# A change to a kernel

A Trainium2 kernel in Tile for eight cores. Each change is traced through the code before it is run; then its result is given, and at the end why.

## The inputs

From the reference program:

~~~python
D_MODEL = 1024
BATCH = 1
SEQ = 1024
DEPTH = 1
HEAD_DIM = 64
FOX_HEADS = 8
FOX_WIDTH = FOX_HEADS * HEAD_DIM
DIFF_HEADS = 4
DIFF_QK_DIM = 64
DIFF_V_DIM = 2 * DIFF_QK_DIM
DIFF_WIDTH = DIFF_HEADS * DIFF_V_DIM
MIX_WIDTH = FOX_WIDTH + DIFF_WIDTH
D_FF = ((8 * D_MODEL + 767) // 768) * 256
BLOCK_Q = 128
EPS = 1e-6
NEG_INF = -1e30
SPLIT_SIZES = (
    FOX_WIDTH,
    FOX_WIDTH,
    FOX_WIDTH,
    FOX_HEADS,
    2 * DIFF_HEADS * DIFF_QK_DIM,
    2 * DIFF_HEADS * DIFF_QK_DIM,
    DIFF_WIDTH,
)
IN_WIDTH = sum(SPLIT_SIZES)
MIX_WIDTH_2 = D_MODEL
POOL_WIDTH = MIX_WIDTH_2 // 2
POOL_WINDOWS = (2, 4, 8, 16)
N_POOL_GROUPS = len(POOL_WINDOWS)
POOL_GROUP = POOL_WIDTH // N_POOL_GROUPS
NA_WIDTH = MIX_WIDTH_2 - POOL_WIDTH
NA_HEAD_DIM = 64
NA_HEADS = NA_WIDTH // NA_HEAD_DIM
GRID_W = 64
WIN_ROWS = 8
WIN_COLS = 16
COL_BLOCK = 16
COL_BAND = 2 * WIN_COLS
N_COL_BLOCKS = GRID_W // COL_BLOCK
D_FF_2 = 4 * D_MODEL
IN_WIDTH_2 = POOL_WIDTH + 3 * NA_WIDTH
def setup_float32(seed=0):
    out = dict(first_inputs(seed))
    for name, value in second_inputs(seed + 1).items():
        if name != "x":
            out[name + "_2"] = value
    return out
def setup_float32(seed=0):
    import zlib
    import numpy as np
    out = dict(_drawn_inputs(seed))
    spreads = {}
    factors = {'lambda_k1': 3.017,
     'lambda_q2': 3.182,
     'diff_norm_g': 4.685,
     'ffn_norm_g': 4.048,
     'norm_mix_g_2': 4.786,
     'norm_mlp_g_2': 3.349,
     'final_g_2': 2.875}
    for name, (base, spread) in spreads.items():
        noise = np.random.default_rng([zlib.crc32(name.encode()), seed]).standard_normal(out[name].shape)
        drawn = base * np.exp(spread * noise) if base else spread * noise
        out[name] = __import__('jax').numpy.asarray(drawn.astype(out[name].dtype))
    for name, factor in factors.items():
        out[name] = (out[name] * factor).astype(out[name].dtype)
    return out
def setup_inputs():
    return {k: jnp.asarray(v).astype(jnp.bfloat16) for k, v in setup_float32(0).items()}
~~~

## The kernel

This version passes the check below. Parts that the changes do not touch are left out, as marked.

~~~python
import concourse.bass as bass
from concourse import mybir
from concourse.kernels.custom_comms.mesh import tile_mesh_allgather_device, tile_mesh_alltoall_device
F32 = mybir.dt.float32
BF = mybir.dt.bfloat16
FH = mybir.dt.float16
AF = mybir.ActivationFunctionType
ALU = mybir.AluOpType
AX = mybir.AxisListType
G = [list(range(8))]
C8 = ("core_a", "core_b", "hbm")
EPS = 1e-6
NEG = -1e30
def input_shard_spec():
    return {
        "b_forget": (None, C8),
        "w_gate": (None, None, C8),
        "w_up": (None, None, C8),
        "w_down": (None, C8, None),
        "rpb_2": (None, C8, None, None),
        "w_up_2": (None, None, C8),
        "w_down_2": (None, C8, None),
    }
def kernel(tc, ins, outs):
    nc = tc.nc
    with (
        tc.sbuf_pool(name="cst", bufs=1) as cst,
        tc.sbuf_pool(name="wts", bufs=1) as wts,
        tc.sbuf_pool(name="big", bufs=1) as big,
        tc.sbuf_pool(name="wk", bufs=3) as wk,
        tc.psum_pool(name="ps", bufs=6) as psp,
        tc.psum_pool(name="tp", bufs=2) as tpp,
        tc.tile_pool(name="dr", bufs=1, space=bass.MemoryType.DRAM) as drp,
    ):
        _body(tc, nc, ins, outs, cst, wts, big, wk, psp, tpp, drp)
def _body(tc, nc, ins, outs, cst, wts, big, wk, psp, tpp, drp):
    def after(b, a):
        tc.add_manual_dep(b.ins, a.ins.name, mybir.DependencyInfo(mybir.DependencyClass.NoSync, mybir.DependencyReason.DATA), reason="order")
        return b
    def chain(*xs_):
        for a, b in zip(xs_, xs_[1:]):
            after(b, a)
        return xs_[-1]
    class InOrder:
        def __init__(self, eng):
            self.eng, self.on, self.last = eng, True, None
        def order(self, on):
            self.on, self.last = on, None
        def __getattr__(self, name):
            f = getattr(self.eng, name)
            def g(*a, **k):
                r = f(*a, **k)
                if self.on:
                    if self.last is not None:
                        after(r, self.last)
                    self.last = r
                return r
            return g
    V, A, P, T, S = nc.vector, nc.scalar, nc.gpsimd, InOrder(nc.tensor), nc.sync
    V = InOrder(V)
    V.order(False)
    def ps():
        return psp.tile([128, 512], F32, name="ps")
    def tpb(dt=FH):
        return tpp.tile([128, 1024], dt, name="tp")
    def tpf():
        return tpp.tile([128, 512], F32, name="tp")
    late = []
    A.preload_act_table_set("natural_log_exp_and_others")
    def col(name, ap, k):
        t_ = cst.tile([128, k], BF, name=name)
        (S if late else A).dma_start(out=t_[:], in_=ap.rearrange("(k p) -> p k", p=128))
        f_ = cst.tile([128, k], F32, name=name + "f")
        late.append(lambda: P.tensor_copy(f_[:], t_[:]))
        return f_
    def bcast(name, ap, n, eng=A):
        t_ = cst.tile([128, n], BF, name=name)
        eng.dma_start(out=t_[:], in_=ap.rearrange("(o n) -> o n", o=1).broadcast_to([128, n]))
        return t_
    x_d = ins["x"][0]
    xa = wts.tile([128, 8192], BF, name="xa")
    xs = [xa[:, t * 1024:(t + 1) * 1024] for t in range(8)]
    def load_x(ts_):
        for t in ts_:
            S.dma_start(out=xs[t], in_=x_d[t * 128:(t + 1) * 128, :])
    load_x(range(4))
    zw = cst.tile([128, 512], BF, name="zw")
    V.memset(zw[:], 0.0)
    def warm(n):
        p_ = ps()
        for _ in range(n):
            T.matmul(p_[:], lhsT=zw[:, 0:128], rhs=zw[:], start=True, stop=True)
    warm(5)
    ident = cst.tile([128, 128], BF, name="ident")
    identh = cst.tile([128, 128], FH, name="identh")
    identf = cst.tile([128, 128], F32, name="identf")
    onesb = cst.tile([128, 128], BF, name="onesb")
    onesf = cst.tile([128, 128], F32, name="onesf")
    epst = cst.tile([128, 1], F32, name="epst")
    P.memset(onesb[:], 1.0)
    P.affine_select(out=ident[:], in_=onesb[:], pattern=[[1, 128]], compare_op=ALU.is_equal, fill=0.0, base=0, channel_multiplier=-1)
    P.memset(onesf[:], 1.0)
    P.memset(epst[:], EPS)
    eps2 = cst.tile([128, 1], F32, name="eps2")
    P.memset(eps2[:], EPS * EPS)
    P.affine_select(out=identf[:], in_=onesf[:], pattern=[[1, 128]], compare_op=ALU.is_equal, fill=0.0, base=0, channel_multiplier=-1)
    g_mix = col("g_mix", ins["mix_norm_g"][0], 8)
    sp = S.partition_id()
    w_in = ins["w_in"][0].rearrange("(k p) n -> p k n", p=128)
    W0 = wts.tile([128, 3072], BF, name="W0")
# ... lines 111 to 114 left out
    WF = wts.tile([128, 8, 64], BF, name="WF")
    WD = wts.tile([128, 8, 128], BF, name="WD")
    WL = wts.tile([128, 8, 1], BF, name="WL")
# ... lines 118 to 122 left out
    WA = wts.tile([128, 8, 256], FH, name="WA")
    WV = wts.tile([128, 8, 193], FH, name="WV")
# ... lines 125 to 127 left out
    mhalf = cst.tile([128, 4], F32, name="mhalf")
    P.memset(mhalf[:], -0.5)
    trif = cst.tile([128, 128], F32, name="trif")
    P.affine_select(out=trif[:], in_=onesf[:], pattern=[[1, 128]], compare_op=ALU.is_ge, fill=0.0, base=0, channel_multiplier=-1)
    cmask = cst.tile([128, 128], BF, name="cmask")
    zb = cst.tile([128, 128], BF, name="zb")
    P.memset(zb[:], 0.0)
    P.affine_select(out=cmask[:], in_=zb[:], pattern=[[-1, 128]], compare_op=ALU.is_ge, fill=NEG, base=0, channel_multiplier=1)
    tab = cst.tile([128, 8, 2], F32, name="tab")
# ... lines 137 to 140 left out
    my = cst.tile([128, 2], F32, name="my")
    P.tensor_copy(my[:], tab[:, bass.ds(pp, 1), :].rearrange("p a b -> p (a b)"))
    vp = V.partition_id()
    hT = big.tile([128, 8, 1024], BF, name="hT")
    junk = wk.tile([128, 1024], BF, name="junk", bufs=1)
    ss8 = cst.tile([128, 8], F32, name="ss8")
    r8 = cst.tile([128, 8], F32, name="r8")
    rb = big.tile([128, 1024], F32, name="rb")
    def rsq(a_, name):
        l = wk.tile([128, a_.shape[1]], F32, name=name + "l", bufs=2)
        r = wk.tile([128, a_.shape[1]], F32, name=name, bufs=2)
        A.activation(out=l[:], in_=a_, func=AF.Ln, bias=epst[:, 0:1])
        A.activation(out=r[:], in_=l[:], func=AF.Exp, scale=-0.5)
        return r
    def pow_half(a_, n, name):
        r = wk.tile([128, n], F32, name=name, bufs=4)
        P.tensor_tensor(out=r[:], in0=a_, in1=mhalf[:, 0:n], op=ALU.pow)
        return r
    dv, ac = [], []
# ... lines 160 to 172 left out
    def sq_(t):
        ac.append(A.activation(out=junk[:], in_=xs[t], func=AF.Square, scale=1.0 / 32, accum_out=ss8[:, t:t + 1]))
    def rms(hf):
        c4 = slice(hf * 4, hf * 4 + 4)
        cs = slice(hf * 512, hf * 512 + 512)
        l = wk.tile([128, 4], F32, name="l8", bufs=2)
        ac.append(A.activation(out=l[:], in_=ss8[:, c4], func=AF.Ln, bias=epst[:, 0:1]))
        ac.append(A.activation(out=r8[:, c4], in_=l[:], func=AF.Exp, scale=-0.5))
        pb = ps()
        for j in range(4):
            t = hf * 4 + j
            T.matmul(pb[:, j * 128:(j + 1) * 128], lhsT=r8[:, t:t + 1].broadcast_to([128, 128]), rhs=identf[:], start=True, stop=True)
        ac.append(A.copy(rb[:, cs], pb[:]))
    qf = big.tile([128, 1024], FH, name="qf")
    kf = big.tile([128, 1024], FH, name="kf")
    qd = big.tile([128, 1024], FH, name="qd")
    kd = big.tile([128, 1024], FH, name="kd")
    vt = big.tile([128, 8, 194], FH, name="vt")
    z = big.tile([128, 8], F32, name="z")
    Ekd = big.tile([128, 8, 8], FH, name="Ekd")
# ... lines 193 to 195 left out
    Ekf = big.tile([128, 8, 8], FH, name="Ekf")
    P.tensor_copy(Ekf[:], Ekd[:])
    Ekn = big.tile([128, 8, 8], FH, name="Ekn")
    P.tensor_copy(Ekn[:], Ekd[:])
    pos = cst.tile([128, 8, 2], F32, name="pos")
    P.iota(pos[:, :, 0], pattern=[[128, 8]], base=0, channel_multiplier=0, allow_small_or_imprecise_dtypes=True)
    P.iota(pos[:, :, 1], pattern=[[0, 8]], base=0, channel_multiplier=1, allow_small_or_imprecise_dtypes=True)
    V.tensor_scalar(Ekd[:, :, 0:2], pos[:], my[:, 0:1], 1.0 / 64, op0=ALU.mult, op1=ALU.mult)
    def k_extras(E, kT, lo):
        pt = tpb()
        for t in range(8):
            T.transpose(pt[lo:lo + 8, t * 128:(t + 1) * 128], E[:, t, :], identh[:])
        for i in range(2):
            A.copy(kT[lo:lo + 8, i * 512:i * 512 + 512], pt[lo:lo + 8, i * 512:i * 512 + 512])
    def proj_qk(hf, qk):
        cs = slice(hf * 512, hf * 512 + 512)
        for wo, (a, b), sc in (((0, (qf, qd), 0.125), (128, (kf, kd), 1.0))[qk],):
            p_ = ps()
            for k in range(8):
                T.matmul(p_[:], lhsT=WA[:, k, wo:wo + 128], rhs=hT[:, k, cs], start=(k == 0), stop=(k == 7))
        def evac():
            for o_, lo in ((b, 64), (a, 0)):
                dv.append(V.scalar_tensor_tensor(out=o_[lo:lo + 64, cs], in0=p_[lo:lo + 64, :], scalar=sc, in1=rb[lo:lo + 64, cs], op0=ALU.mult, op1=ALU.mult))
        return evac
    def proj_v(ts_):
        for t in ts_:
            p_ = ps()
            for k in range(8):
                T.matmul(p_[:, 0:193], lhsT=hT[:, k, t * 128:(t + 1) * 128], rhs=WV[:, k, :], start=(k == 0), stop=(k == 7))
            A.activation(out=vt[:, t, 1:193], in_=p_[:, 0:192], func=AF.Copy, scale=r8[:, t:t + 1])
            V.scalar_tensor_tensor(out=z[:, t:t + 1], in0=p_[:, 192:193], scalar=r8[:, t:t + 1], in1=bfg[:], op0=ALU.mult, op1=ALU.add)
# ... lines 227 to 242 left out
    dv.append(V.tensor_tensor(out=WV[:, :, 0:64], in0=WF[:], in1=g_mix[:].unsqueeze(2).broadcast_to([128, 8, 64]), op=ALU.mult))
    dv.append(V.tensor_tensor(out=WV[:, :, 192:193], in0=WL[:], in1=g_mix[:].unsqueeze(2), op=ALU.mult))
# ... lines 245 to 257 left out
    Wo = wts.tile([128, 8, 1024], BF, name="Wo")
    S.dma_start(out=Wo[:], in_=ins["w_out"][0].rearrange("(k p) n -> p k n", p=128))
    Wgu = wts.tile([128, 16 * 352], BF, name="Wgu")
# ... lines 261 to 264 left out
    FT = (128, 128, 96)
    Wd = wts.tile([128, 3, 1024], BF, name="Wd")
    for i, n in enumerate(FT):
        S.dma_start(out=Wd[0:n, i, :], in_=ins["w_down"][0][i * 128:i * 128 + n, :])
    w_in2 = ins["w_in_2"][0].rearrange("(k p) n -> p k n", p=128)
    W2 = wts.tile([128, 8, 256], BF, name="W2")
    for o, c in ((0, 512), (64, 1024), (128, 1536), (192, 0)):
        S.dma_start(out=W2[:, :, o:o + 64], in_=w_in2[:, :, bass.ds(sp * 64 + c, 64)])
    Wo2 = wts.tile([128, 8, 1024], BF, name="Wo2")
    S.dma_start(out=Wo2[:], in_=ins["w_out_2"][0].rearrange("(k p) n -> p k n", p=128))
    Wp = wts.tile([128, 4, 128], BF, name="Wp")
    S.dma_start(out=Wp[:], in_=ins["w_pool_2"][0].rearrange("g c d -> c g d"))
    Wu2 = wts.tile([128, 8, 512], BF, name="Wu2")
    S.dma_start(out=Wu2[:], in_=ins["w_up_2"][0].rearrange("(k p) n -> p k n", p=128))
    Wd2 = wts.tile([128, 4, 1024], BF, name="Wd2")
    S.dma_start(out=Wd2[:], in_=ins["w_down_2"][0].rearrange("(k p) n -> p k n", p=128))
    g_ffn = col("g_ffn", ins["ffn_norm_g"][0], 8)
    g_dif = col("g_dif", ins["diff_norm_g"][0], 1)
    g_mix2 = col("g_mix2", ins["norm_mix_g_2"][0], 8)
    g_mlp2 = col("g_mlp2", ins["norm_mlp_g_2"][0], 8)
    psc = col("psc", ins["pool_scale_2"][0], 4)
    g_fin = col("g_fin", ins["final_norm_g"], 8)
    gfin2 = bcast("gfin2", ins["final_g_2"], 1024, S)
    gd8 = cst.tile([128, 1], F32, name="gd8")
    ggm = cst.tile([128, 8], F32, name="ggm")
    late.append(lambda: P.tensor_tensor(out=ggm[:], in0=g_fin[:], in1=g_mix2[:], op=ALU.mult))
    gsq = cst.tile([128, 8, 128], BF, name="gsq")
    gs8 = cst.tile([128, 8], F32, name="gs8")
    late.append(lambda: P.tensor_tensor(out=gs8[:], in0=g_fin[:], in1=g_fin[:], op=ALU.mult))
    late.append(lambda: P.tensor_scalar(gs8[:], gs8[:], EPS, None, op0=ALU.add))
    late.append(lambda: P.tensor_copy(gsq[:], gs8[:].unsqueeze(2).broadcast_to([128, 8, 128])))
    late.append(lambda: P.tensor_scalar(gd8[:], g_dif[:], 0.8, None, op0=ALU.mult))
    e12 = cst.tile([128, 2], F32, name="e12")
    for i in range(2):
        V.scalar_tensor_tensor(out=junk[:, 0:64], in0=lams[2 * i][:], scalar=1.0, in1=lams[2 * i + 1][:], op0=ALU.mult, op1=ALU.mult, accum_out=e12[:, i:i + 1])
    A.activation(out=e12[:], in_=e12[:], func=AF.Exp)
    nlam = cst.tile([128, 1], F32, name="nlam")
    V.tensor_tensor(out=nlam[:], in0=e12[:, 1:2], in1=e12[:, 0:1], op=ALU.subtract)
    V.tensor_scalar(nlam[:], nlam[:], -0.2, None, op0=ALU.add)
    def decay():
        az = wk.tile([128, 8], F32, name="az")
        V.scalar_tensor_tensor(out=az[:], in0=z[:], scalar=-1.0, in1=z[:], op0=ALU.mult, op1=ALU.max)
        A.activation(out=az[:], in_=az[:], func=AF.Exp, scale=-1.0)
        A.activation(out=az[:], in_=az[:], func=AF.Ln, bias=1.0)
        lf = wk.tile([128, 8], F32, name="lf")
        V.scalar_tensor_tensor(out=lf[:], in0=z[:], scalar=0.0, in1=az[:], op0=ALU.min, op1=ALU.subtract)
        inc = wk.tile([128, 8], F32, name="inc")
        V.tensor_tensor_scan(out=inc[:], data0=onesf[:, 0:8], data1=lf[:], initial=0.0, op0=ALU.mult, op1=ALU.add)
        V.tensor_tensor(out=inc[:], in0=inc[:], in1=lf[:], op=ALU.subtract)
        dec.append((lf, inc))
    def decay2():
        lf, inc = dec[0]
        pc = tpf()
        T.matmul(pc[:, 0:8], lhsT=trif[:], rhs=lf[:], start=True, stop=False)
        T.matmul(pc[:, 0:8], lhsT=onesf[:], rhs=inc[:], start=False, stop=True)
        r1 = wk.tile([128, 8], F32, name="r1", bufs=1)
        A.activation(out=r1[:], in_=pc[:, 0:8], func=AF.Copy, scale=-1.0 / 64)
        P.tensor_copy(Ekf[:, :, 0], r1[:])
        P.tensor_tensor(out=r1[:], in0=r1[:], in1=Ekf[:, :, 0], op=ALU.subtract)
        P.tensor_copy(Ekf[:, :, 1], r1[:])
        P.tensor_tensor(out=r1[:], in0=r1[:], in1=Ekf[:, :, 1], op=ALU.subtract)
        P.tensor_copy(Ekf[:, :, 2], r1[:])
    dec = []
    class Unit:
        def __init__(self, t, kts, qT, kT, rows, lo, Eq, bias_qk, bias_kq, vap, dv, lcol, out_ap):
            self.__dict__.update(locals())
            self.qs = slice(t * 128, (t + 1) * 128)
            self.ch = [kts[i:i + 4] for i in range(0, len(kts), 4)]
        def scores(self):
            nm = wk.tile([128, 1], F32, name="nm", bufs=4)
            mx = wk.tile([128, 2], F32, name="mx", bufs=4) if len(self.ch) > 1 else None
            for ci, c in enumerate(self.ch):
                p_ = ps()
                w = len(c) * 128
                b = self.bias_qk(c)
                T.matmul(p_[:, 0:w], lhsT=self.qT[self.rows, self.qs], rhs=self.kT[self.rows, c[0] * 128:c[0] * 128 + w], start=True, stop=(b is None))
                if b is not None:
                    off, bap, wid = b
                    T.matmul(p_[:, off:off + wid], lhsT=ident[:], rhs=bap, start=False, stop=True)
                if mx is None:
                    V.tensor_reduce(out=nm[:], in_=p_[:, 0:w], axis=AX.X, op=ALU.max, negate=True)
                else:
                    V.tensor_reduce(out=mx[:, ci:ci + 1], in_=p_[:, 0:w], axis=AX.X, op=ALU.max)
            if mx is not None:
                V.tensor_reduce(out=nm[:], in_=mx[:], axis=AX.X, op=ALU.max, negate=True)
            E = self.Eq[:, self.t, :]
            P.tensor_copy(E[:, 3:4], nm[:])
            self.anchor = P.tensor_tensor(out=E[:, 4:5], in0=nm[:], in1=E[:, 3:4], op=ALU.subtract).ins
        def maxima(self):
            lo = self.lo
            pt = tpb(BF)
            T.transpose(pt[lo:lo + 8, 0:128], self.Eq[:, self.t, :], ident[:])
            self.i_max = V.tensor_scalar(self.qT[lo:lo + 8, self.qs], pt[lo:lo + 8, 0:128], 1.0 / 64, None, op0=ALU.mult).ins
        def probs(self):
            self.PT = wk.tile([128, 1024], FH, name="PT", bufs=3)
            for ci, c in enumerate(self.ch):
                p_ = ps()
                for j, kt in enumerate(c):
                    b = self.bias_kq(kt)
                    o_ = p_[:, j * 128:(j + 1) * 128]
                    T.matmul(o_, lhsT=self.kT[self.rows, kt * 128:(kt + 1) * 128], rhs=self.qT[self.rows, self.qs], start=True, stop=(b is None))
                    if b is not None:
                        T.matmul(o_, lhsT=b, rhs=ident[:], start=False, stop=True)
                w = len(c) * 128
                self.i_exp = A.activation(out=self.PT[:, ci * 512:ci * 512 + w], in_=p_[:, 0:w], func=AF.Exp).ins
        def values(self):
            po = tpf()
            n = len(self.kts)
            dv = self.dv
            for i, kt in enumerate(self.kts):
                T.matmul(po[:, 0:dv + 1], lhsT=self.PT[:, i * 128:(i + 1) * 128], rhs=self.vap(kt), start=(i == 0), stop=(i == n - 1))
            rl = wk.tile([128, 1], F32, name="rl", bufs=4)
            V.reciprocal(rl[:], po[:, self.lcol:self.lcol + 1])
            o0 = 1 if self.lcol == 0 else 0
            A.activation(out=self.out_ap, in_=po[:, o0:o0 + dv], func=AF.Copy, scale=rl[:, 0:1])
    def attend(units, hooks, mid, dummies):
        n = len(units)
        for i in range(n + 5):
            for f in hooks.get(i, ()):
                f()
            if i < n:
                units[i].scores()
            if 0 <= i - 2 < n:
                units[i - 2].maxima()
            for f in mid.get(i, ()):
                f()
            if i in dummies:
                warm(dummies[i])
            if 0 <= i - 3 < n:
                units[i - 3].probs()
            if 0 <= i - 4 < n:
                units[i - 4].values()
    def new_Eq(name):
        Eq = big.tile([128, 8, 8], BF, name=name)
        P.memset(Eq[:], 0.0)
        P.memset(Eq[:, :, 0:3], 4096.0)
        return Eq
    def causal_qk(t):
        return lambda c: ((t - c[0]) * 128, cmask[:], 128) if c[-1] == t else None
    def causal_kq(t):
        return lambda kt: cmask[:] if kt == t else None
    def tables():
        zf = cst.tile([64, 19 * 96], BF, name="zf")
        P.memset(zf[:], 0.0)
        Qd = drp.tile([64 * 19 * 96], BF, name="Qd")
        qt = Qd[:]
        S.dma_start(out=qt.rearrange("(q f) -> q f", q=64), in_=zf[:])
        rp = ins["rpb_2"][0][0]
        S.dma_start(
            out=bass.AP(tensor=qt.tensor, offset=qt.offset + 2 * 96 + 1, ap=[[19 * 96 + 1, 64], [96, 15], [1, 31]]),
            in_=rp.unsqueeze(0).broadcast_to([64, 15, 31]),
        )
        TB = cst.tile([128, 18, 64], BF, name="TB")
        q3 = qt.rearrange("(q s f) -> q s f", q=64, f=96)
        for i in range(2):
            S.dma_start(out=TB[i * 64:(i + 1) * 64, :, :], in_=q3[:, 1 - i:19 - i, 16:80])
        c0 = cst.tile([128, 1], F32, name="c0")
        for i in range(2):
            P.iota(c0[i * 64:(i + 1) * 64, :], pattern=[[0, 1]], base=-8, channel_multiplier=1, allow_small_or_imprecise_dtypes=True)
        P.tensor_scalar(c0[:], c0[:], 0.0, 48.0, op0=ALU.max, op1=ALU.min)
        kc = cst.tile([128, 64], F32, name="kc")
        P.iota(kc[:], pattern=[[1, 64]], base=0, channel_multiplier=0, allow_small_or_imprecise_dtypes=True)
        P.tensor_scalar(kc[:], kc[:], c0[:, 0:1], None, op0=ALU.subtract)
        ok = cst.tile([128, 64], F32, name="ok")
        P.tensor_scalar(ok[:], kc[:], 0.0, None, op0=ALU.is_ge)
        P.tensor_scalar(kc[:], kc[:], 15.0, None, op0=ALU.is_le)
        P.tensor_tensor(out=ok[:], in0=ok[:], in1=kc[:], op=ALU.mult)
        ng = cst.tile([128, 64], F32, name="ng")
        P.tensor_scalar(ng[:], ok[:], 1.0, -NEG, op0=ALU.subtract, op1=ALU.mult)
        P.tensor_tensor(out=TB[:], in0=TB[:], in1=ok[:].unsqueeze(1).broadcast_to([128, 18, 64]), op=ALU.mult)
        P.tensor_tensor(out=TB[:], in0=TB[:], in1=ng[:].unsqueeze(1).broadcast_to([128, 18, 64]), op=ALU.add)
        rm = cst.tile([128, 18], F32, name="rm")
        P.memset(rm[:], NEG)
        for i in range(2):
            P.memset(rm[i * 64:(i + 1) * 64, 4 + i:12 + i], 0.0)
        TI = cst.tile([128, 18, 64], BF, name="TI")
        P.tensor_tensor(out=TI[:], in0=TB[:], in1=rm[:].unsqueeze(2).broadcast_to([128, 18, 64]), op=ALU.add)
        dd = cst.tile([128, 3, 128], F32, name="dd")
        P.iota(dd[:], pattern=[[128, 3], [-1, 128]], base=-128, channel_multiplier=1, allow_small_or_imprecise_dtypes=True)
        nh_ = cst.tile([128, 2], F32, name="nh_")
        P.tensor_scalar(nh_[:, 0:1], my[:, 1:2], -1.0, None, op0=ALU.mult)
        b1 = cst.tile([128, 3, 128], F32, name="b1")
        P.tensor_scalar(b1[:], dd[:], nh_[:, 0:1], None, op0=ALU.is_ge)
        P.tensor_scalar(dd[:], dd[:], my[:, 1:2], None, op0=ALU.is_lt)
        BM = cst.tile([128, 3, 128], BF, name="BM")
        P.tensor_tensor(out=BM[:], in0=b1[:], in1=dd[:], op=ALU.mult)
        tk = cst.tile([128, 8], F32, name="tk")
        P.iota(tk[:], pattern=[[128, 8]], base=0, channel_multiplier=1, allow_small_or_imprecise_dtypes=True)
        th = cst.tile([128, 8], F32, name="th")
        P.tensor_scalar(th[:], tk[:], my[:, 1:2], 1024.0, op0=ALU.add, op1=ALU.min)
        P.tensor_scalar(tk[:], tk[:], my[:, 1:2], 0.0, op0=ALU.subtract, op1=ALU.max)
        rc = cst.tile([128, 8], F32, name="rc")
        V.tensor_tensor(out=rc[:], in0=th[:], in1=tk[:], op=ALU.subtract)
        V.reciprocal(rc[:], rc[:])
        qn = big.tile([128, 1024], FH, name="qn")
        kn = big.tile([128, 1024], FH, name="kn")
        P.memset(qn[64:72, :], 64.0)
        vu = big.tile([128, 8, 129], FH, name="vu")
        P.memset(vu[:, :, 0:1], 1.0)
        Eqn = new_Eq("Eqn")
        return zf, TB, TI, BM, rc, qn, kn, vu, Eqn
    sD = big.tile([128, 8, 128], FH, name="sD")
    sF = big.tile([128, 8, 64], FH, name="sF")
    Eqd, Eqf = new_Eq("Eqd"), new_Eq("Eqf")
    rD = big.tile([128, 8, 128], FH, name="rD")
    rF = big.tile([128, 8, 64], FH, name="rF")
    units = [Unit(t, list(range(t + 1)), qd, kd, slice(0, 128), 0, Eqd, causal_qk(t), causal_kq(t), lambda kt: vt[:, kt, 65:194], 128, 128, sD[:, t, :]) for t in range(8)]
    units += [Unit(t, list(range(t + 1)), qf, kf, slice(0, 72), 64, Eqf, causal_qk(t), causal_kq(t), lambda kt: vt[:, kt, 0:65], 64, 0, sF[:, t, :]) for t in range(8)]
    df = big.tile([128, 4, 128], F32, name="df")
    dn = big.tile([128, 4, 128], FH, name="dn")
    mT = big.tile([128, 8, 128], FH, name="mT")
    x1T = rb[:].rearrange("p (k j) -> p k j", k=8)
    x2 = big.tile([128, 1024], F32, name="x2")
    x2T = x2[:].rearrange("p (k j) -> p k j", k=8)
    y = big.tile([128, 1024], F32, name="y")
    yT = y[:].rearrange("p (k j) -> p k j", k=8)
    own = big.tile([128, 4, 256], FH, name="own")
    on1 = cst.tile([128, 128], BF, name="on1")
    late.append(lambda: P.memset(on1[:], 1.0))
    def heads_T(r_, k0):
        pt = tpb()
        f_ = r_.rearrange("p a b -> p (a b)")
        for i in range(4):
            T.transpose(pt[:, i * 128:(i + 1) * 128], f_[:, i * 128:(i + 1) * 128], identh[:])
        o_ = mT[:, k0:k0 + 4, :].rearrange("p a b -> p (a b)")
        A.copy(o_[:, 0:256], pt[:, 0:256])
        V.tensor_copy(o_[:, 256:512], pt[:, 256:512])
    def out_proj(W, ks, base, out, tail=None):
        pp_ = [ps(), ps()]
        for hh in range(2):
            for f in range(4):
                ft = hh * 4 + f
                for i, k in enumerate(ks):
                    T.matmul(pp_[hh][:, f * 128:(f + 1) * 128], lhsT=W[:, k, ft * 128:(ft + 1) * 128], rhs=mT[:, k, :], start=(i == 0), stop=(i == 3))
        for f0, nf in ((0, 4), (4, 2), (6, 2)):
            o = (f0 % 4) * 128
            V.tensor_tensor(out=out[:, f0:f0 + nf, :], in0=pp_[f0 // 4][:, o:o + nf * 128].rearrange("p (a b) -> p a b", b=128), in1=base(f0, nf), op=ALU.add)
            if tail is not None:
                tail(f0, nf)
    def sq_sum(xT, accs):
        def go(f0, nf):
            sq = wk.tile([128, 512], BF, name="sq", bufs=2)
            A.activation(out=sq[:, 0:nf * 128], in_=xT[:, f0:f0 + nf, :].rearrange("p a b -> p (a b)"), func=AF.Square)
            for w, acc in accs:
                for f in range(nf):
                    T.matmul(acc[:, 0:128], lhsT=w(f0 + f), rhs=sq[:, f * 128:(f + 1) * 128], start=(f0 + f == 0), stop=(f0 + f == 7))
        return go
    def rs_b(acc, bias, name):
        l = wk.tile([128, 128], F32, name="rsl", bufs=1)
        r = wk.tile([128, 128], F32, name=name, bufs=1)
        A.activation(out=l[:], in_=acc, func=AF.Ln, scale=1.0 / 1024, bias=bias)
        A.activation(out=r[:], in_=l[:], func=AF.Exp, scale=-0.5)
        return r
    def gather(xT, r, g, parts):
        warm(8)
        for k in range(8):
            V.scalar_tensor_tensor(out=own[:, k // 2, (k % 2) * 128:(k % 2) * 128 + 128], in0=xT[:, k, :], scalar=g[:, k:k + 1], in1=r[:], op0=ALU.mult, op1=ALU.mult)
        with tc.collective(replica_groups=G, shared_outs=list(parts), sems=4) as cc:
            for i in range(4):
                inc = cc.remote_dma_broadcast_einops(parts[i], own[:, i, :], remote_sem=cc.sems[i], repeat="R p f -> S p R f")
            for i in range(4):
                cc.wait_inc(cc.sems[i], inc, acquire=[parts[i]])
    def diff_a():
        rD4 = rD[:].rearrange("p (h c) d -> p h c d", c=2)
        P.tensor_scalar(df[:], rD4[:, :, 1, :], nlam[:, 0:1], None, op0=ALU.mult)
        P.tensor_tensor(out=df[:], in0=df[:], in1=rD4[:, :, 0, :], op=ALU.add)
    def diff_s():
        ss4 = wk.tile([128, 4], F32, name="ss4", bufs=1)
        for h in range(4):
            V.scalar_tensor_tensor(out=junk[:, 0:128], in0=df[:, h, :], scalar=1.0 / 128, in1=df[:, h, :], op0=ALU.mult, op1=ALU.mult, accum_out=ss4[:, h:h + 1])
        dec.append(rsq(ss4[:], "r4"))
    def diff_n():
        r4 = dec[-1]
        V.tensor_tensor(out=dn[:], in0=df[:], in1=r4[:].unsqueeze(2).broadcast_to([128, 4, 128]), op=ALU.mult)
    def diff_t():
        pt = tpb()
        for i in range(4):
            T.transpose(pt[:, i * 128:(i + 1) * 128], dn[:, i, :], identh[:])
        V.tensor_scalar(mT[:, 4:8, :].rearrange("p a b -> p (a b)"), pt[:, 0:512], gd8[:, 0:1], None, op0=ALU.mult)
    def diff_b():
        out_proj(Wo, (4, 5, 6, 7), lambda f, n: hT[:, f:f + n, bass.ds(vp * 128, 128)], x2T)
    def lates():
        with tc.issue_after(units[4].anchor):
            for f in late:
                f()
    attend(units, {
        0: [lambda: proj_v(range(3))],
        1: [lambda: proj_v(range(3, 6))],
        2: [lambda: proj_v((6, 7))],
        3: [decay],
        5: [decay2, lates],
        7: [lambda: k_extras(Ekf, kf, 64)],
        12: [lambda: tile_mesh_alltoall_device(tc, rD[:], sD[:], replica_groups=G)],
        14: [diff_a],
        17: [lambda: V.order(True)],
    }, {17: [diff_s], 18: [diff_n], 19: [diff_t]}, {i: 1 + (i > 15) for i in range(10, 20)})
    tile_mesh_alltoall_device(tc, rF[:], sF[:], replica_groups=G)
    diff_b()
    heads_T(rF[:], 0)
    acc = tpf()
    out_proj(Wo, (0, 1, 2, 3), lambda f, n: x2T[:, f:f + n, :], x1T, sq_sum(x1T, [(lambda f: on1[:], acc)]))
    hTf = hT[:].rearrange("p a b -> p (a b)")
    ag = [hTf.bitcast(FH)[:, i * 2048:(i + 1) * 2048].rearrange("p (a b) -> p a b", a=8) for i in range(4)]
    r = rs_b(acc[:, 0:128], epst[:, 0:1], "rT")
    tc.keep_in_program_order(A.preload_act_table_set("silu_and_others"))
    gather(x1T, r, g_ffn, ag)
    V.order(False)
    dum = cst.tile([128, 1], F32, name="dum")
    anchor = P.tensor_copy(dum[:], own[:, 3, 255:256]).ins
    def sumsq(x_, s_):
        A.activation(out=junk[:, 0:x_.shape[1]], in_=x_, func=AF.Square, scale=1.0 / 32, accum_out=s_)
    def plus(s_, n, name):
        a_ = wk.tile([128, 1], F32, name=name, bufs=4)
        V.tensor_reduce(out=a_[:], in_=s_, axis=AX.X, op=ALU.add)
        return a_
    def hrhs(parts, k, hf):
        return parts[k // 2][:, hf * 4:hf * 4 + 4, (k % 2) * 128:(k % 2) * 128 + 128]
    def htok(parts, k, t):
        return parts[k // 2][:, t, (k % 2) * 128:(k % 2) * 128 + 128]
    aT = W0[:, 0:3072].bitcast(FH).rearrange("p (i n) -> p i n", i=3)
    for hf in range(2):
        cs = slice(hf * 512, hf * 512 + 512)
        acc = []
        for i, n in enumerate(FT):
            acc.append((i, n, Wg, ps()))
            acc.append((i, n, Wu, ps()))
        for kk in range(4) if hf == 0 else range(1):
            for i, n, W, p_ in acc:
                for k in range(kk * 2, kk * 2 + 2) if hf == 0 else range(8):
                    T.matmul(p_[0:n, :], lhsT=W[:, k, i * 128:i * 128 + n], rhs=hrhs(ag, k, hf), start=(k == 0), stop=(k == 7))
        for i, n in enumerate(FT):
            sg = wk.tile([128, 512], FH, name="sg")
            A.activation(out=sg[0:n, :], in_=acc[2 * i][3][0:n, :], func=AF.Silu)
            V.tensor_tensor(out=aT[0:n, i, cs], in0=acc[2 * i + 1][3][0:n, :], in1=sg[0:n, :], op=ALU.mult)
    CH = ((0, 512), (512, 384), (896, 128))
    def chunks(ap):
        return [ap[:, 8 * o:8 * (o + n)].rearrange("p (a b) -> p a b", a=8) for o, n in CH]
    CHF = ((0, 4), (4, 3), (7, 1))
    def down_T(sends, recvs, go):
        with tc.collective(replica_groups=G, shared_outs=list(recvs), sems=3) as cc:
            for c, (f0, nf) in enumerate(CHF):
                for hf in range(2):
                    for f in range(nf):
# ... lines 608 to 614 left out
        def sums(c):
            n_ = CHF[c][1] * 128
            p_ = ps()
            for r_ in range(8):
                T.matmul(p_[:, 0:n_], lhsT=identh[:], rhs=recvs[c][:, r_, :], start=(r_ == 0), stop=(r_ == 7))
            return p_
        def adds(c, p_):
            f0, nf = CHF[c]
            V.tensor_tensor(out=x2T[:, f0:f0 + nf, :], in0=p_[:, 0:nf * 128].rearrange("p (a b) -> p a b", b=128), in1=x1T[:, f0:f0 + nf, :], op=ALU.add)
            go(f0, nf)
# ... lines 625 to 629 left out
        adds(2, p2)
    def down_reduce(aT_, W, kts, sends, recvs, idt, resid, x_out, s_, gb, xg, sg_):
        with tc.collective(replica_groups=G, shared_outs=list(recvs), sems=3) as cc:
            for c, (o, n_) in enumerate(CH):
                for t in range(8):
                    p_ = ps()
                    for i, n in enumerate(kts):
                        T.matmul(p_[:, 0:n_], lhsT=aT_[0:n, i, t * 128:(t + 1) * 128], rhs=W[0:n, i, o:o + n_], start=(i == 0), stop=(i == len(kts) - 1))
                    (V.tensor_copy if t % 2 else A.copy)(sends[c][:, t, :], p_[:, 0:n_])
                inc = cc.remote_dma_broadcast_einops(recvs[c], sends[c], remote_sem=cc.sems[c], rearrange="R p S f -> S p R f")
            for c in range(3):
                cc.wait_inc(cc.sems[c], inc, acquire=[recvs[c]])
        for c, (o, n_) in enumerate(CH):
            cs = slice(o, o + n_)
            p_ = ps()
            for r_ in range(8):
                T.matmul(p_[:, 0:n_], lhsT=idt[:], rhs=recvs[c][:, r_, :], start=(r_ == 0), stop=(r_ == 7))
            V.tensor_tensor(out=x_out[:, cs], in0=p_[:, 0:n_], in1=resid[:, cs], op=ALU.add)
            sumsq(x_out[:, cs], s_[:, c:c + 1])
            V.tensor_tensor(out=xg[:, cs], in0=x_out[:, cs], in1=gb[:, cs], op=ALU.mult)
# ... lines 650 to 653 left out
    rcv_h = chunks(xa[:].bitcast(FH))
    a1, ag1 = tpf(), tpf()
    down_T(snd_h, rcv_h, sq_sum(x2T, [(lambda f: gsq[:, f, :], ag1), (lambda f: on1[:], a1)]))
    r12 = rs_b(ag1[:, 0:128], eps2[:, 0:1], "rT")
    gather(x2T, r12, ggm, ag)
    r1 = rs_b(a1[:, 0:128], epst[:, 0:1], "r1T")
    for k in range(8):
        V.scalar_tensor_tensor(out=yT[:, k, :], in0=x2T[:, k, :], scalar=g_fin[:, k:k + 1], in1=r1[:], op0=ALU.mult, op1=ALU.mult)
    with tc.issue_after(anchor):
        zf, TB, TI, BM, rc, qn, kn, vu, Eqn = tables()
    k_extras(Ekn, kn, 64)
    def vu_out(t, p_):
        (V.tensor_copy if t % 2 else A.copy)(vu[:, t, 1:129], p_[:, 0:128])
    pq = [ps(), ps()]
    pv = [ps() for _ in range(4)]
    for i in range(4):
        for hf in range(2):
            for k in (2 * i, 2 * i + 1):
                T.matmul(pq[hf][:], lhsT=W2[:, k, 0:128], rhs=hrhs(ag, k, hf), start=(k == 0), stop=(k == 7))
        for t in range(4):
            for k in (2 * i, 2 * i + 1):
                T.matmul(pv[t][:, 0:128], lhsT=htok(ag, k, t), rhs=W2[:, k, 128:256], start=(k == 0), stop=(k == 7))
    for hf in range(2):
        cs = slice(hf * 512, hf * 512 + 512)
        V.tensor_scalar(qn[0:64, cs], pq[hf][0:64, :], 0.125, None, op0=ALU.mult)
        A.copy(kn[0:64, cs], pq[hf][64:128, :])
    for t in range(4):
        vu_out(t, pv[t])
    def vu_late():
        for t in range(4, 8):
            p_ = ps()
            for k in range(8):
                T.matmul(p_[:, 0:128], lhsT=htok(ag, k, t), rhs=W2[:, k, 128:256], start=(k == 0), stop=(k == 7))
            vu_out(t, p_)
    sP = big.tile([128, 8, 64], FH, name="sP")
    def pooling(ts_):
        for t in ts_:
            p_ = tpf()
            js = [j for j in (-1, 0, 1) if 0 <= t + j < 8]
            for i, j in enumerate(js):
                T.matmul(p_[:, 0:64], lhsT=BM[:, j + 1, :], rhs=vu[:, t + j, 65:129], start=(i == 0), stop=(i == len(js) - 1))
            V.scalar_tensor_tensor(out=sP[:, t, :], in0=p_[:, 0:64], scalar=rc[:, t:t + 1], in1=vu[:, t, 65:129], op0=ALU.mult, op1=ALU.subtract)
    rP = big.tile([128, 8, 64], FH, name="rP")
    def pool_a():
        pt = tpb()
        rP2 = rP[:].rearrange("p a b -> p (a b)")
        for i in range(4):
            T.transpose(pt[:, i * 128:(i + 1) * 128], rP2[:, i * 128:(i + 1) * 128], identh[:])
        A.copy(pT[:].rearrange("p a b -> p (a b)"), pt[:, 0:512])
    def pool_b():
        p_ = ps()
        for i in range(4):
            T.matmul(p_[:, i * 128:(i + 1) * 128], lhsT=Wp[:, i, :], rhs=pT[:, i, :], start=True, stop=True)
        V.tensor_tensor(out=mT[:, 0:4, :], in0=p_[:].rearrange("p (a b) -> p a b", a=4), in1=psc[:].unsqueeze(2).broadcast_to([128, 4, 128]), op=ALU.mult)
    def pool_c():
        out_proj(Wo2, (0, 1, 2, 3), lambda f, n: yT[:, f:f + n, :], yT)
    pT = big.tile([128, 4, 128], FH, name="pT")
    sN = big.tile([128, 8, 64], FH, name="sN")
    nu = []
    KT = [(0, 4), (0, 4), (0, 5), (1, 6), (2, 7), (3, 8), (4, 8), (4, 8)]
    for t in range(8):
        tb = (TI if 2 <= t <= 5 else TB)[:].rearrange("p s f -> p (s f)")
        def bqk(c, t=t, tb=tb):
            s0 = (2 * (c[0] - t) + 8) * 64
            return 0, tb[:, s0:s0 + 128 * len(c)], 128 * len(c)
        def bkq(kt, t=t, tb=tb):
            s0 = (2 * (kt - t) + 8) * 64
            return tb[:, s0:s0 + 128]
        nu.append(Unit(t, list(range(*KT[t])), qn, kn, slice(0, 72), 64, Eqn, bqk, bkq, lambda kt: vu[:, kt, 0:65], 64, 0, sN[:, t, :]))
    attend(nu, {
        1: [vu_late],
        2: [lambda: pooling(range(4))],
        3: [lambda: pooling(range(4, 8))],
        4: [lambda: tile_mesh_alltoall_device(tc, rP[:], sP[:], replica_groups=G)],
        9: [lambda: V.order(True), pool_a],
    }, {10: [pool_b]}, {0: 3, 1: 2, 2: 2, 3: 2, 4: 2, 8: 1, 9: 1, 10: 2, 11: 2})
    rN = big.tile([128, 8, 64], FH, name="rN")
    tile_mesh_alltoall_device(tc, rN[:], sN[:], replica_groups=G)
    pool_c()
    heads_T(rN[:], 4)
    acc = tpf()
    x3T = x1T
    out_proj(Wo2, (4, 5, 6, 7), lambda f, n: yT[:, f:f + n, :], x3T, sq_sum(x3T, [(lambda f: on1[:], acc)]))
    r = rs_b(acc[:, 0:128], epst[:, 0:1], "rT")
    gather(x3T, r, g_mlp2, ag)
    V.order(False)
    aT2 = Wgu[:, 0:4096].rearrange("p (i n) -> p i n", i=4)
    for hf in range(2):
        cs = slice(hf * 512, hf * 512 + 512)
        acc = [ps() for _ in range(4)]
        for kk in range(4) if hf == 0 else range(1):
            for i in range(4):
                for k in range(kk * 2, kk * 2 + 2) if hf == 0 else range(8):
                    T.matmul(acc[i][:], lhsT=Wu2[:, k, i * 128:(i + 1) * 128], rhs=hrhs(ag, k, hf), start=(k == 0), stop=(k == 7))
        for i in range(4):
            rl = wk.tile([128, 512], BF, name="sg")
            A.activation(out=rl[:], in_=acc[i][:], func=AF.Relu)
            V.tensor_tensor(out=aT2[:, i, cs], in0=acc[i][:], in1=rl[:], op=ALU.mult)
    for hh in range(2):
        pt = tpf()
        for f in range(4):
            T.transpose(pt[:, f * 128:(f + 1) * 128], x3T[:, hh * 4 + f, :], identf[:])
        A.copy(x2[:, hh * 512:hh * 512 + 512], pt[:])
    x3, x4 = x2, rb
    snd_b = chunks(Wo[:].rearrange("p a b -> p (a b)"))
    rcv_b = chunks(xa[:])
    s3 = wk.tile([128, 3], F32, name="s3", bufs=4)
    down_reduce(aT2, Wd2, (128,) * 4, snd_b, rcv_b, ident, x3, x4, s3, gfin2, y, None)
    r = rsq(plus(s3[:], 3, "a1")[:], "rn")
    of = big.tile([128, 4, 256], BF, name="of")
# ... lines 764 to 779 left out
~~~

## The check

Each version is built for the chip and then run in the instruction-level simulator with its race detector on. The run must end, and the outputs must be finite and agree with the reference within bounds. A version can fail by a data race, a semaphore race, a deadlock, NaN or inf, wrong values, a read of memory that it has not written, or a refusal by the build. The simulator fills memory that was never written with NaN and refuses most reads of bytes that still belong to an earlier tile. Tile gives a tile its slot at its first write; tiles of one tag take their slots in the order in which the code first writes them, while other ready work may be reordered; a deadlock over slots is found when the kernel is built. The race detector takes semaphore waits and drains, with what follows from them, as order. Queue order serves between TensorE's matmuls and transposes, except in the row-tile case below; on another engine it does not order a compute instruction's write after an earlier compute instruction's read, whatever the distance. It also counts as data races, when nothing orders them, two engines on one PSUM bank and 32-partition quadrant, reads included; two matmuls from different row tiles of one tiling mode into one bank and quadrant; and two Pool instructions in which different Q7 cores both read or both write the same 16 partitions, the cores being counted from each operand's start partition. A wait on an engine's compute instruction covers its earlier compute instructions. Most reads of SBUF or PSUM bytes last written under another tensor's name are refused, padding included.

## Change 1, to the kernel above

~~~diff
--- before.py
+++ after.py
@@ -65,13 +65,13 @@
         return tpp.tile([128, 1024], dt, name="tp")
     def tpf():
         return tpp.tile([128, 512], F32, name="tp")
-    late = []
+    late, later = [], []
     A.preload_act_table_set("natural_log_exp_and_others")
     def col(name, ap, k):
         t_ = cst.tile([128, k], BF, name=name)
         (S if late else A).dma_start(out=t_[:], in_=ap.rearrange("(k p) -> p k", p=128))
         f_ = cst.tile([128, k], F32, name=name + "f")
-        late.append(lambda: P.tensor_copy(f_[:], t_[:]))
+        (late if name in ("g_mix", "g_ffn", "g_dif") else later).append(lambda: P.tensor_copy(f_[:], t_[:]))
         return f_
     def bcast(name, ap, n, eng=A):
         t_ = cst.tile([128, n], BF, name=name)
@@ -287,12 +287,12 @@
     gfin2 = bcast("gfin2", ins["final_g_2"], 1024, S)
     gd8 = cst.tile([128, 1], F32, name="gd8")
     ggm = cst.tile([128, 8], F32, name="ggm")
-    late.append(lambda: P.tensor_tensor(out=ggm[:], in0=g_fin[:], in1=g_mix2[:], op=ALU.mult))
+    later.append(lambda: P.tensor_tensor(out=ggm[:], in0=g_fin[:], in1=g_mix2[:], op=ALU.mult))
     gsq = cst.tile([128, 8, 128], BF, name="gsq")
     gs8 = cst.tile([128, 8], F32, name="gs8")
-    late.append(lambda: P.tensor_tensor(out=gs8[:], in0=g_fin[:], in1=g_fin[:], op=ALU.mult))
-    late.append(lambda: P.tensor_scalar(gs8[:], gs8[:], EPS, None, op0=ALU.add))
-    late.append(lambda: P.tensor_copy(gsq[:], gs8[:].unsqueeze(2).broadcast_to([128, 8, 128])))
+    later.append(lambda: P.tensor_tensor(out=gs8[:], in0=g_fin[:], in1=g_fin[:], op=ALU.mult))
+    later.append(lambda: P.tensor_scalar(gs8[:], gs8[:], EPS, None, op0=ALU.add))
+    later.append(lambda: P.tensor_copy(gsq[:], gs8[:].unsqueeze(2).broadcast_to([128, 8, 128])))
     late.append(lambda: P.tensor_scalar(gd8[:], g_dif[:], 0.8, None, op0=ALU.mult))
     e12 = cst.tile([128, 2], F32, name="e12")
     for i in range(2):
@@ -326,17 +326,24 @@
         P.tensor_copy(Ekf[:, :, 2], r1[:])
     dec = []
     class Unit:
-        def __init__(self, t, kts, qT, kT, rows, lo, Eq, bias_qk, bias_kq, vap, dv, lcol, out_ap):
+        def __init__(self, t, kts, qT, kT, rows, lo, Eq, bias_qk, bias_kq, vap, dv, lcol, out_ap, add_max=False):
             self.__dict__.update(locals())
             self.qs = slice(t * 128, (t + 1) * 128)
             self.ch = [kts[i:i + 4] for i in range(0, len(kts), 4)]
         def scores(self):
             nm = wk.tile([128, 1], F32, name="nm", bufs=4)
             mx = wk.tile([128, 2], F32, name="mx", bufs=4) if len(self.ch) > 1 else None
+            mx2 = wk.tile([128, 2], F32, name="mx2", bufs=4) if self.add_max else None
             for ci, c in enumerate(self.ch):
                 p_ = ps()
                 w = len(c) * 128
                 b = self.bias_qk(c)
+                if self.add_max:
+                    T.matmul(p_[:, 0:w], lhsT=self.qT[self.rows, self.qs], rhs=self.kT[self.rows, c[0] * 128:c[0] * 128 + w], start=True, stop=True)
+                    V.tensor_tensor_reduce(
+                        out=junk[:, 0:w], in0=p_[:, 0:w], in1=b[1], scale=1.0, scalar=(-3.0e38 if ci == 0 else mx2[:, ci - 1:ci]),
+                        op0=ALU.add, op1=ALU.max, accum_out=mx2[:, ci:ci + 1])
+                    continue
                 T.matmul(p_[:, 0:w], lhsT=self.qT[self.rows, self.qs], rhs=self.kT[self.rows, c[0] * 128:c[0] * 128 + w], start=True, stop=(b is None))
                 if b is not None:
                     off, bap, wid = b
@@ -345,6 +352,12 @@
                     V.tensor_reduce(out=nm[:], in_=p_[:, 0:w], axis=AX.X, op=ALU.max, negate=True)
                 else:
                     V.tensor_reduce(out=mx[:, ci:ci + 1], in_=p_[:, 0:w], axis=AX.X, op=ALU.max)
+            if self.add_max:
+                E = self.Eq[:, self.t, :]
+                n = len(self.ch) - 1
+                P.tensor_copy(E[:, 5:6], mx2[:, n:n + 1])
+                P.tensor_tensor(out=E[:, 6:7], in0=mx2[:, n:n + 1], in1=E[:, 5:6], op=ALU.subtract)
+                return
             if mx is not None:
                 V.tensor_reduce(out=nm[:], in_=mx[:], axis=AX.X, op=ALU.max, negate=True)
             E = self.Eq[:, self.t, :]
@@ -448,21 +461,24 @@
         P.tensor_scalar(dd[:], dd[:], my[:, 1:2], None, op0=ALU.is_lt)
         BM = cst.tile([128, 3, 128], BF, name="BM")
         P.tensor_tensor(out=BM[:], in0=b1[:], in1=dd[:], op=ALU.mult)
-        tk = cst.tile([128, 8], F32, name="tk")
-        P.iota(tk[:], pattern=[[128, 8]], base=0, channel_multiplier=1, allow_small_or_imprecise_dtypes=True)
-        th = cst.tile([128, 8], F32, name="th")
-        P.tensor_scalar(th[:], tk[:], my[:, 1:2], 1024.0, op0=ALU.add, op1=ALU.min)
-        P.tensor_scalar(tk[:], tk[:], my[:, 1:2], 0.0, op0=ALU.subtract, op1=ALU.max)
-        rc = cst.tile([128, 8], F32, name="rc")
-        V.tensor_tensor(out=rc[:], in0=th[:], in1=tk[:], op=ALU.subtract)
-        V.reciprocal(rc[:], rc[:])
+        TF = cst.tile([128, 3, 128], F32, name="TF")
+        for v, b_ in enumerate((512, 0, 896)):
+            P.iota(TF[:, v, :], pattern=[[1, 128]], base=b_, channel_multiplier=0, allow_small_or_imprecise_dtypes=True)
+        P.tensor_scalar(b1[:], TF[:], my[:, 1:2], 1024.0, op0=ALU.add, op1=ALU.min)
+        P.tensor_scalar(TF[:], TF[:], my[:, 1:2], 0.0, op0=ALU.subtract, op1=ALU.max)
+        V.tensor_tensor(out=TF[:], in0=b1[:], in1=TF[:], op=ALU.subtract)
+        V.reciprocal(TF[:], TF[:])
+        SB = cst.tile([128, 3, 3, 128], FH, name="SB")
+        for v in range(3):
+            P.tensor_tensor(out=SB[:, v, :, :], in0=BM[:], in1=TF[:, v, :].unsqueeze(1).broadcast_to([128, 3, 128]), op=ALU.mult)
+            P.tensor_tensor(out=SB[:, v, 1, :], in0=SB[:, v, 1, :], in1=ident[:], op=ALU.subtract)
         qn = big.tile([128, 1024], FH, name="qn")
         kn = big.tile([128, 1024], FH, name="kn")
         P.memset(qn[64:72, :], 64.0)
         vu = big.tile([128, 8, 129], FH, name="vu")
         P.memset(vu[:, :, 0:1], 1.0)
         Eqn = new_Eq("Eqn")
-        return zf, TB, TI, BM, rc, qn, kn, vu, Eqn
+        return zf, TB, TI, SB, qn, kn, vu, Eqn
     sD = big.tile([128, 8, 128], FH, name="sD")
     sF = big.tile([128, 8, 64], FH, name="sF")
     Eqd, Eqf = new_Eq("Eqd"), new_Eq("Eqf")
@@ -555,7 +571,7 @@
         5: [decay2, lates],
         7: [lambda: k_extras(Ekf, kf, 64)],
         12: [lambda: tile_mesh_alltoall_device(tc, rD[:], sD[:], replica_groups=G)],
-        14: [diff_a],
+        13: [diff_a],
         17: [lambda: V.order(True)],
     }, {17: [diff_s], 18: [diff_n], 19: [diff_t]}, {i: 1 + (i > 15) for i in range(10, 20)})
     tile_mesh_alltoall_device(tc, rF[:], sF[:], replica_groups=G)
@@ -660,40 +676,35 @@
     for k in range(8):
         V.scalar_tensor_tensor(out=yT[:, k, :], in0=x2T[:, k, :], scalar=g_fin[:, k:k + 1], in1=r1[:], op0=ALU.mult, op1=ALU.mult)
     with tc.issue_after(anchor):
-        zf, TB, TI, BM, rc, qn, kn, vu, Eqn = tables()
+        for f in later:
+            f()
+        zf, TB, TI, SB, qn, kn, vu, Eqn = tables()
     k_extras(Ekn, kn, 64)
-    def vu_out(t, p_):
-        (V.tensor_copy if t % 2 else A.copy)(vu[:, t, 1:129], p_[:, 0:128])
     pq = [ps(), ps()]
-    pv = [ps() for _ in range(4)]
+    pv = [ps(), ps()]
     for i in range(4):
         for hf in range(2):
             for k in (2 * i, 2 * i + 1):
                 T.matmul(pq[hf][:], lhsT=W2[:, k, 0:128], rhs=hrhs(ag, k, hf), start=(k == 0), stop=(k == 7))
-        for t in range(4):
+        for t in range(8):
             for k in (2 * i, 2 * i + 1):
-                T.matmul(pv[t][:, 0:128], lhsT=htok(ag, k, t), rhs=W2[:, k, 128:256], start=(k == 0), stop=(k == 7))
+                T.matmul(pv[t // 4][:, (t % 4) * 128:(t % 4) * 128 + 128], lhsT=htok(ag, k, t), rhs=W2[:, k, 128:256], start=(k == 0 and t % 4 == 0), stop=(k == 7))
     for hf in range(2):
         cs = slice(hf * 512, hf * 512 + 512)
         V.tensor_scalar(qn[0:64, cs], pq[hf][0:64, :], 0.125, None, op0=ALU.mult)
         A.copy(kn[0:64, cs], pq[hf][64:128, :])
-    for t in range(4):
-        vu_out(t, pv[t])
-    def vu_late():
-        for t in range(4, 8):
-            p_ = ps()
-            for k in range(8):
-                T.matmul(p_[:, 0:128], lhsT=htok(ag, k, t), rhs=W2[:, k, 128:256], start=(k == 0), stop=(k == 7))
-            vu_out(t, p_)
-    sP = big.tile([128, 8, 64], FH, name="sP")
-    def pooling(ts_):
-        for t in ts_:
-            p_ = tpf()
+    V.tensor_copy(vu[:, 0:4, 1:129], pv[0][:].rearrange("p (a b) -> p a b", a=4))
+    A.copy(vu[:, 4:8, 1:129], pv[1][:].rearrange("p (a b) -> p a b", a=4))
+    sP = sD[:].rearrange("p a b -> p (a b)")[:, 0:512].rearrange("p (a b) -> p a b", a=8)
+    def pooling(h):
+        p_ = ps()
+        for t in range(4 * h, 4 * h + 4):
             js = [j for j in (-1, 0, 1) if 0 <= t + j < 8]
+            v = 1 if t == 0 else 2 if t == 7 else 0
             for i, j in enumerate(js):
-                T.matmul(p_[:, 0:64], lhsT=BM[:, j + 1, :], rhs=vu[:, t + j, 65:129], start=(i == 0), stop=(i == len(js) - 1))
-            V.scalar_tensor_tensor(out=sP[:, t, :], in0=p_[:, 0:64], scalar=rc[:, t:t + 1], in1=vu[:, t, 65:129], op0=ALU.mult, op1=ALU.subtract)
-    rP = big.tile([128, 8, 64], FH, name="rP")
+                T.matmul(p_[:, (t % 4) * 64:(t % 4) * 64 + 64], lhsT=SB[:, v, j + 1, :], rhs=vu[:, t + j, 65:129], start=(i == 0), stop=(i == len(js) - 1))
+        A.copy(sP[:, 4 * h:4 * h + 4, :], p_[:, 0:256].rearrange("p (a b) -> p a b", a=4))
+    rP = rD[:].rearrange("p a b -> p (a b)")[:, 0:512].rearrange("p (a b) -> p a b", a=8)
     def pool_a():
         pt = tpb()
         rP2 = rP[:].rearrange("p a b -> p (a b)")
@@ -708,7 +719,7 @@
     def pool_c():
         out_proj(Wo2, (0, 1, 2, 3), lambda f, n: yT[:, f:f + n, :], yT)
     pT = big.tile([128, 4, 128], FH, name="pT")
-    sN = big.tile([128, 8, 64], FH, name="sN")
+    sN = sF[:]
     nu = []
     KT = [(0, 4), (0, 4), (0, 5), (1, 6), (2, 7), (3, 8), (4, 8), (4, 8)]
     for t in range(8):
@@ -719,15 +730,14 @@
         def bkq(kt, t=t, tb=tb):
             s0 = (2 * (kt - t) + 8) * 64
             return tb[:, s0:s0 + 128]
-        nu.append(Unit(t, list(range(*KT[t])), qn, kn, slice(0, 72), 64, Eqn, bqk, bkq, lambda kt: vu[:, kt, 0:65], 64, 0, sN[:, t, :]))
+        nu.append(Unit(t, list(range(*KT[t])), qn, kn, slice(0, 72), 64, Eqn, bqk, bkq, lambda kt: vu[:, kt, 0:65], 64, 0, sN[:, t, :], True))
     attend(nu, {
-        1: [vu_late],
-        2: [lambda: pooling(range(4))],
-        3: [lambda: pooling(range(4, 8))],
+        2: [lambda: pooling(0)],
+        3: [lambda: pooling(1)],
         4: [lambda: tile_mesh_alltoall_device(tc, rP[:], sP[:], replica_groups=G)],
         9: [lambda: V.order(True), pool_a],
     }, {10: [pool_b]}, {0: 3, 1: 2, 2: 2, 3: 2, 4: 2, 8: 1, 9: 1, 10: 2, 11: 2})
-    rN = big.tile([128, 8, 64], FH, name="rN")
+    rN = rF[:]
     tile_mesh_alltoall_device(tc, rN[:], sN[:], replica_groups=G)
     pool_c()
     heads_T(rN[:], 4)
~~~

### Trace

1. Hunks in order.
 - `late, later = [], []`: `col` sends every cast except g_mix, g_ffn and g_dif to `later`.
 - The producers of `ggm`, `gs8` and `gsq` go to `later`; `gd8` stays in `late`.
 - `Unit` gains `add_max`: tile `mx2` (4 bufs), `V.tensor_tensor_reduce`, and Eq columns 5 and 6 instead of 3 and 4.
 - `tables()` drops `tk`, `th`, `rc`; it adds `TF` [128,3,128] F32 and `SB` [128,3,3,128] FH.
 - `diff_a` moves from hook 14 to 13.
 - `later` runs under `issue_after(anchor)` just before `tables()`.
 - `pv` becomes two banks of four 128-column groups; `vu_late` goes.
 - `pooling` uses `SB` in one bank per half; `sP`, `rP`, `sN`, `rN` become views of `sD`, `rD`, `sF`, `rF`.

2. What does `later` hold, in order? The `col` calls give casts for g_mix2, g_mlp2, psc and g_fin (F32 tiles `g_mix2f`, `g_mlp2f`, `pscf`, `g_finf`). Then come `ggm` = g_fin*g_mix2, `gs8` = g_fin squared, `gs8 + EPS`, and `gsq` from `gs8`. These are the only printed writers of those tiles, and `later` is a new name, so no unchanged left-out line can run the list. `lates()` still loops `for f in late` only. The single run is `for f in later: f()`, under `with tc.issue_after(anchor)`.

3. Who reads those bytes, and where in program order? The printed sequence after the gated FFN is:
 - `down_T(snd_h, rcv_h, sq_sum(x2T, [(lambda f: gsq[:, f, :], ag1), ...]))`
 - `r12 = rs_b(ag1[:, 0:128], ...)`
 - `gather(x2T, r12, ggm, ag)`
 - the `yT` loop with `scalar=g_fin[:, k:k + 1]`
 - only then the `with` block that runs `later`.

 Inside `down_T`, the printed `adds` calls `go(f0, nf)`. With CHF (0,4), (4,3), (7,1), the first trip issues `T.matmul(acc[:, 0:128], lhsT=gsq[:, 0, :], ...)`, a middle trip reads `gsq[:, 4, :]`, and the last reads `gsq[:, 7, :]`. The line `adds(2, p2)` is printed, so at least the (7,1) trip is certain despite the left-out part of `down_T`.

4. Could an earlier writer cover those reads? `gsq = cst.tile(...)` only declares the tile; its one fill is the queued `tensor_copy`. The same holds for `ggm`: it is declared, and its `tensor_tensor` is queued. `g_fin` returned by `col` is `f_`, whose only write is the queued cast; the DMA fills `t_`, a different tile. In the version before, all of these ran in hook 5 through `lates`, well ahead of `down_T`. That cover is gone.

5. Could scheduling repair the order? Dependencies are recorded as instructions are traced. A read traced before any write has no producer to wait for, and the later write becomes a write after that read. `issue_after(anchor)` only adds order after `anchor`, not before the readers. So the matmul with `gsq` meets a tile with no write: its slot comes only at a first write that follows. This is a read of memory never written, certain on every schedule.

6. Remaining places: the maxima. Old units put -max in columns 3 and 4; new ones put +max in 5 and 6, which needs Ekn columns 5 and 6 of opposite sign. The lines that fill `Ekd` are left out (193 to 195). `P.memset(qn[64:72, :], 64.0)` makes the scores pass add 64 times the sum of Ekn's columns. A sum of zero is needed there if the maximum is not to carry a large constant, which suggests negative partners in 5 and 6. That is an inference, not a proof.

7. `tensor_tensor_reduce`: in0 is PSUM F32, in1 is the SBUF table slice, so there is one PSUM tensor input. For t=5, KT is (3,8): chunks of 4 and 1, widths 512 and 128. The second has s0 = (2*2+8)*64 = 768, ending at 896 of 1152. `junk` is 1024 wide, and `mx2[:, 0:1]` is written before it seeds chunk 1. The builder's exact rules for this call are not visible.

8. `pv` flags: at k=0, t=0 starts and clears the bank's bits; t=1..3 at k=0 have no start, find clear bits and overwrite. The Trainium skill's PSUM page states this idiom for groups on disjoint columns. At t=4 the second bank starts likewise. As far as the bits go, with `start=(k == 0 and t % 4 == 0)`, after k=7 every column holds its own sum.

9. Pooling groups run one after another in a bank. A later `start=True` clears bits, not data, and the earlier group is already complete. Variants: t=0 uses base 0, t=7 uses 896, the rest 512, whose window does not meet the edges at small half-widths. `SB[:, v, 1, :]` minus `ident` replaces the old subtraction of `vu`.

10. Views: `sP` covers 512 FH columns of `sD`, and `sN` is all of `sF`; the earlier contents were sent by the first block's exchanges. The tiles keep one name, so dependencies are tracked. Space: 4096 bytes leave with sP, rP, sN and rN; 1536 + 2304 plus small tiles arrive, so growth is nil. `diff_a` at 13 still follows the exchange traced at 12.

11. Weighing: the forecast rests on steps 2 to 5. The reads of `gsq`, `ggm` and `g_fin` precede their only writes in the code, and `gsq` in `down_T` should be met first, as a read of a tile never written. The unseen Ekd signs come later, and they and the builder rules of the fused reduce are only possible faults. A build stop at that read is the nearest alternative form.

Verdict before the run: it reads memory that it has not written, or goes out of bounds (chance of passing: 3 in 100).

### Result

The version read memory that it had not written, or went out of bounds.

~~~text
concourse.bass_interp.WorkerFailure: Worker process crashed during simulation: 1 (exit code 1), 2 (exit code 1), 3 (exit code 1), 4 (exit code 1), 5 (exit code 1), 6 (exit code 1), 7 (exit code 1), 8 (exit code 1)
Worker 1 raised RuntimeError: Attempt to read data for sbuf tensor gsq_459 (id: 74) accessed memory that's uninitialized
(The other workers' errors are in this exception's `raised`, and on stderr.)
~~~

## Why change 1 failed

Another version passed the same check. Against the failing version:

~~~diff
--- before.py
+++ after.py
@@ -587,6 +587,9 @@
     V.order(False)
     dum = cst.tile([128, 1], F32, name="dum")
     anchor = P.tensor_copy(dum[:], own[:, 3, 255:256]).ins
+    with tc.issue_after(anchor):
+        for f in later:
+            f()
     def sumsq(x_, s_):
         A.activation(out=junk[:, 0:x_.shape[1]], in_=x_, func=AF.Square, scale=1.0 / 32, accum_out=s_)
     def plus(s_, n, name):
@@ -676,8 +679,6 @@
     for k in range(8):
         V.scalar_tensor_tensor(out=yT[:, k, :], in0=x2T[:, k, :], scalar=g_fin[:, k:k + 1], in1=r1[:], op0=ALU.mult, op1=ALU.mult)
     with tc.issue_after(anchor):
-        for f in later:
-            f()
         zf, TB, TI, SB, qn, kn, vu, Eqn = tables()
     k_extras(Ekn, kn, 64)
     pq = [ps(), ps()]
@@ -688,7 +689,7 @@
                 T.matmul(pq[hf][:], lhsT=W2[:, k, 0:128], rhs=hrhs(ag, k, hf), start=(k == 0), stop=(k == 7))
         for t in range(8):
             for k in (2 * i, 2 * i + 1):
-                T.matmul(pv[t // 4][:, (t % 4) * 128:(t % 4) * 128 + 128], lhsT=htok(ag, k, t), rhs=W2[:, k, 128:256], start=(k == 0 and t % 4 == 0), stop=(k == 7))
+                T.matmul(pv[t // 4][:, (t % 4) * 128:(t % 4) * 128 + 128], lhsT=htok(ag, k, t), rhs=W2[:, k, 128:256], start=(k == 0 and t % 4 == 0), stop=(k == 7 and t % 4 == 3))
     for hf in range(2):
         cs = slice(hf * 512, hf * 512 + 512)
         V.tensor_scalar(qn[0:64, cs], pq[hf][0:64, :], 0.125, None, op0=ALU.mult)
~~~

The reported fault is a read of `gsq` before anything has written it. The change queues the only writers of `g_fin`, `ggm`, `gs8` and `gsq` in `later`. It runs the list at `for f in later`, directly before `tables()`.

The readers come earlier in the code. `down_T(snd_h, rcv_h, sq_sum(x2T, [(lambda f: gsq[:, f, :], ag1), ...]))` uses `gsq` as `lhsT`. `gather(x2T, r12, ggm, ag)` reads `ggm`, and the `yT` loop reads `g_fin`. A read traced with no earlier write has no producer to wait for, and `issue_after(anchor)` orders the writers after `anchor`, not before these readers. That follows from the code; the message names `gsq` as uninitialized.

The original kernel has the same readers. There `lates`, in hook 5 of the first `attend`, ran these writers long before `down_T`.

The repair moves the loop over `later` to right after `anchor` is made, before `down_T`. It also changes `stop=` in the `pv` matmuls, which neither writes nor reads `gsq`. Tile then sees each write before its read, so the repair cures the fault.

A chip would be harmed too, by the code (not run): the matmul would take whatever bytes lie in that SBUF space as weights, so `ag1`, `r12` and the gathered activations would be wrong.

The trace in hindsight. The forecast was right. Steps 2 to 4 decided it: they list the writers, the earlier readers and the lost cover from `lates`; step 5 adds that nothing orders the late writes first. Step 3's first and middle trips rest on left-out lines of `down_T`; the printed `adds(2, p2)` alone carries the finding. Step 6 guessed at the left-out `Ekd` fill, and step 7 left the rules for `tensor_tensor_reduce` open. The message settles neither in full, since it only shows that the build got through; the passing version keeps both pieces of code and passes, so in the simulator neither is a fault. Step 8 weighed only `start=` for `pv`; the passing version has another `stop=` there, and neither run shows whether the first one was a fault. Step 11's alternative, a build stop, did not occur: the message comes from simulation.

To carry over. When a change moves deferred setup writes to a later point, list every tile they fill and find its first reader in program order, including readers passed in as lambdas. An added ordering after an anchor does not put the writes before those readers.
